# A change to a kernel

A Trainium2 kernel in Tile. Each change is traced through the code before it is run; then its result is given, and at the end why.

## The inputs

From the reference program:

~~~python
D_MODEL = 1024
BATCH = 1
SEQ = 512
DEPTH = 1
D_CONV = 1024
CONV_K = 31
D_RNN = 1280
LRU_HEADS = 16
LRU_BLOCK = D_RNN // LRU_HEADS
LRU_CONV_K = 4
LRU_C = 8.0
D_FF = ((int(math.ceil(8 * D_MODEL / 3)) + 255) // 256) * 256
IN_SPLITS = (2 * D_CONV, D_RNN, D_RNN, D_MODEL, D_MODEL)
D_IN = sum(IN_SPLITS)
EPS = 1e-6
kernel_name = "hybrid_conformer_conv_rglru_gated_block"
_drawn_inputs = setup_inputs
def setup_inputs(seed: int = 0) -> dict:
    key = jax.random.key(seed)
    ks = jax.random.split(key, 32)
    f32 = jnp.float32
    L = DEPTH
    def nrm(k, shape, fan_in, scale=1.0):
        return jax.random.normal(k, shape, f32) * (scale * fan_in ** -0.5)
    def small(k, shape, s=0.02):
        return jax.random.normal(k, shape, f32) * s
    x = jax.random.normal(ks[0], (BATCH, SEQ, D_MODEL), f32)
    a0 = jax.random.uniform(ks[16], (L, D_RNN), f32, 0.9, 0.999)
    lru_lambda = jnp.log(a0) - jnp.log1p(-a0)
    return {
        "x": x,
        "norm1_g": 1.0 + small(ks[1], (L, D_MODEL)),
        "w_in": nrm(ks[2], (L, D_MODEL, D_IN), D_MODEL),
        "b_in": small(ks[3], (L, D_IN)),
        "conv_dw_w": nrm(ks[4], (L, CONV_K, D_CONV), CONV_K),
        "conv_dw_b": small(ks[5], (L, D_CONV)),
        "conv_ln_g": 1.0 + small(ks[6], (L, D_CONV)),
        "conv_ln_b": small(ks[7], (L, D_CONV)),
        "conv_w_out": nrm(ks[8], (L, D_CONV, D_MODEL), D_CONV),
        "conv_b_out": small(ks[9], (L, D_MODEL)),
        "lru_conv_w": nrm(ks[10], (L, LRU_CONV_K, D_RNN), LRU_CONV_K),
        "lru_conv_b": small(ks[11], (L, D_RNN)),
        "lru_wa": nrm(ks[12], (L, LRU_HEADS, LRU_BLOCK, LRU_BLOCK), LRU_BLOCK),
        "lru_ba": small(ks[13], (L, D_RNN)),
        "lru_wx": nrm(ks[14], (L, LRU_HEADS, LRU_BLOCK, LRU_BLOCK), LRU_BLOCK),
        "lru_bx": small(ks[15], (L, D_RNN)),
        "lru_lambda": lru_lambda,
        "lru_w_out": nrm(ks[17], (L, D_RNN, D_MODEL), D_RNN),
        "w_mix_out": nrm(ks[18], (L, D_MODEL, D_MODEL), D_MODEL),
        "norm2_g": 1.0 + small(ks[19], (L, D_MODEL)),
        "ffn_w1": nrm(ks[20], (L, D_MODEL, D_FF), D_MODEL),
        "ffn_w3": nrm(ks[21], (L, D_MODEL, D_FF), D_MODEL),
        "ffn_w2": nrm(ks[22], (L, D_FF, D_MODEL), D_FF),
        "norm_f_g": 1.0 + small(ks[23], (D_MODEL,)),
    }
def setup_inputs(seed=0):
    import zlib
    import numpy as np
    out = dict(_drawn_inputs(seed))
    spreads = {}
    factors = {'norm1_g': 5.179,
     'b_in': 2.971,
     'conv_dw_b': 16.362,
     'conv_ln_g': 40.078,
     'conv_ln_b': 42.212,
     'conv_b_out': 30.379,
     'lru_conv_b': 11.073,
     'lru_ba': 41.321,
     'lru_bx': 35.742,
     'norm2_g': 16.303,
     'norm_f_g': 24.489}
    for name, (base, spread) in spreads.items():
        noise = np.random.default_rng([zlib.crc32(name.encode()), seed]).standard_normal(out[name].shape)
        drawn = base * np.exp(spread * noise) if base else spread * noise
        out[name] = __import__('jax').numpy.asarray(drawn.astype(out[name].dtype))
    for name, factor in factors.items():
        out[name] = (out[name] * factor).astype(out[name].dtype)
    return out
~~~

## The kernel

This version passes the check below. Parts that the changes do not touch are left out, as marked.

~~~python
from contextlib import ExitStack
import concourse.bass as bass
import concourse.tile as tile
from concourse import mybir
from concourse.masks import make_identity
from concourse._compat import with_exitstack
F32 = mybir.dt.float32
F32R = mybir.dt.float32r
AF = mybir.ActivationFunctionType
ALU = mybir.AluOpType
P = 128
T = 512
D = 1024
DC = 1024
DR = 1280
DF = 2816
KC = 31
KL = 4
EPS = 1e-6
LRU_C = 8.0
NH, HB = 16, 80
NT = T // P
ND = D // P
NR = DR // P
NF = DF // P
SLOTS, SHORT, GATES = 59, 5, 6
RAW = 4
HL = 5
AHEAD = 4
WARM = 14
FEW, MANY = 32, 112
LAG = 12
STARTED = ((0, 2, 4), (5, 7, 9, 10))
BEGUN = tuple(k for ks in STARTED for k in ks)
ADDED = tuple(k for k in BEGUN if k)
WIDE = tuple(range(1, 11))
APART = (("b21", 9), ("b21", 10))
SUMS_FROM, SUMS_AHEAD = 7, 3
GATES_AT = 6
SEED_AT = 4
LATE_FIRST, LATE_AHEAD = 4, 2
SUMS_AT, SUMS_STEP, SUMS_LAG, STORE_LAG = 4, 3, 2, 4
ROWS = [
    ("norm1_g", 8), ("lru_lambda", 10), ("b_in", 52), ("lru_ba", 10), ("lru_bx", 10),
    ("conv_dw_b", 8), ("conv_ln_g", 8), ("conv_ln_b", 8), ("conv_b_out", 8), ("lru_conv_b", 10),
    ("norm2_g", 8), ("lru_conv_w", 40), ("conv_dw_w", 248),
]
N_FIRST = 5
def gate_pieces():
    out = []
    for j in range(5):
        lo, hi = P * j, P * (j + 1)
        heads = range(lo // HB, (hi - 1) // HB + 1)
        main, runs, blocks, at = [], [], [], 0
        for h in heads:
            c0, c1 = max(lo, HB * h), min(hi, HB * (h + 1))
            main.append((c0 - lo, c1 - c0, c0 - lo, c1 - c0, h, c0 - HB * h, c0 - HB * h))
            for r0, r1 in ((HB * h, c0), (c1, HB * (h + 1))):
                if r1 > r0:
                    assert r0 // P == (r1 - 1) // P
                    runs.append((at, r1 - r0, r0 // P, r0 % P))
                    blocks.append((at, r1 - r0, c0 - lo, c1 - c0, h, r0 - HB * h, c0 - HB * h))
                    at += r1 - r0
        assert at == (112 if j % 2 else FEW)
        out.append((main, runs, blocks))
    return out
@with_exitstack
def tile_block(ctx, tc, a, out):
    nc = tc.nc
    pool = lambda name, bufs, **k: ctx.enter_context(tc.tile_pool(name=name, bufs=bufs, **k))
    consts = pool("consts", 1)
    raws = pool("raws", RAW)
    hls = pool("hls", HL)
    wsums = pool("wsums", 2)
    psum = pool("psum", 6, space=bass.MemoryType.PSUM)
    psum2 = pool("psum2", 2, space=bass.MemoryType.PSUM)
    def tiles(tag, bufs):
        p_ = pool(tag, bufs)
        return lambda name, dtype=F32: p_.tile([P, T], dtype, tag=tag, name=name)
    longt, shortt, gatet = tiles("long", SLOTS), tiles("short", SHORT), tiles("gate", GATES)
    def pairt(name, dtype=F32R):
        return longt(f"{name}h", dtype), longt(f"{name}l", dtype)
    def bank(name):
        return psum.tile([P, T], F32, tag="mm", name=name)
    def bank2(name):
        return psum2.tile([P, T], F32, tag="cv", name=name)
    vec, act, pe, pool_e = nc.vector, nc.scalar, nc.tensor, nc.gpsimd
    newest = {}
    def sub(eng, o, x, y):
        return eng.tensor_tensor(out=o, in0=x, in1=y, op=ALU.subtract)
    def split_to(h, l, full, eng, copy=act.copy):
        copy(h, full)
        if eng is vec and "tie" in newest:
            with tc.issue_after(newest["tie"]):
                last = sub(eng, l, full, h.bitcast(F32))
        else:
            last = sub(eng, l, full, h.bitcast(F32))
        if eng is pool_e:
            newest["sub"] = last.ins
        return h, l, last
    def split(name, full, eng, p_=None, copy=act.copy):
        p_ = p_ or pairt(name)
        return split_to(*p_, full, eng, copy)[:2]
    chunks = []
    held = {}
    emitted = [0]
    def wchunk(key, src, kt, cols, where="hl", lo=pool_e, after=None):
        chunks.append((key, src, kt, cols, where, lo, after))
    class Later:
        def tensor_tensor(self, **operands):
            self.operands = operands
    class InHalves:
        def tensor_tensor(self, out, in0, in1, op):
            for cs in (slice(0, T), slice(T, 2 * T)):
                last = pool_e.tensor_tensor(out=out[:, cs], in0=in0[:, cs], in1=in1[:, cs], op=op)
            return last
    def emit_chunk(copy=act.copy, lo_by=None):
        if emitted[0] == GATES_AT:
            load_gates()
        key, src, kt, cols, where, lo, after = chunks[emitted[0]]
# ... lines 121 to 125 left out
        else:
            raw = raws.tile([P, 1024], F32, tag="raw", name=f"raw_{key}")
# ... lines 128 to 140 left out
        elif where != "long":
            hl = hls.tile([P, 2, 1024], F32R, tag="hl", name=f"hl_{key}")
# ... lines 143 to 151 left out
    def emit_to(n, copy=act.copy, lo_by=None):
        while emitted[0] < min(len(chunks), n):
            emit_chunk(copy, lo_by)
    def weights(key, ahead=AHEAD):
        i = next(i for i, c in enumerate(chunks) if c[0] == key)
        emit_to(i + 1 + ahead)
        return held.pop(key)
    w_in = a["w_in"][0].rearrange("(k p) n -> p k n", p=P)
    def w_in_chunk(m):
        wchunk(f"in{m}", w_in[:, :, m * P : (m + 1) * P], ND, P)
    GLU, RX, RG, GA, GB = 0, 16, 26, 36, 44
    pieces = gate_pieces()
    dram = ctx.enter_context(tc.tile_pool(name="dram", bufs=1, space=bass.MemoryType.DRAM))
    both = dram.tile([DR, 2 * HB], F32, tag="both", name="both")
    gate_rows = both.rearrange("r (g n) -> r g n", g=2)
    def load_gates():
      with tc.issue_after(newest["load"]):
        for gi, name in enumerate(("lru_wa", "lru_wx")):
            nc.sync.dma_start(gate_rows[:, gi, :], a[name][0].rearrange("h r n -> (h r) n"))
# ... lines 171 to 173 left out
        def load(raw):
            pool_e.memset(raw[:, :512], 0.0)
            v = gate_view(raw[:, :512])
            for ei, blk in ((0, main), (1, blocks)):
                for r, nr, c, ncol, h, hr, hc in blk:
                    at_ = HB * (h + 8 * (j // 5)) + hr
                    nc.sync.dma_start(v[r : r + nr, :, ei, c : c + ncol], gate_rows[at_ : at_ + nr, :, hc : hc + ncol])
        def below(rv, h):
            if j % 5 % 2 == 0:
                x, y_ = (gate_view(v)[:, :, 1, :] for v in (rv, h))
                vec.tensor_copy(y_[FEW : 2 * FEW], x[:FEW])
                sub(pool_e, y_[2 * FEW : 3 * FEW], x[:FEW], y_[:FEW].bitcast(F32))
        wchunk(f"gate{j}", load, 1, 512, after=below)
    ORDER = """u0 u1 rx0 rx1 gb0 rx2 u2 g0 rx3 gb1 g1 u3 rx4 g2 gb2 r0 r1 u4 g3 rx5 rg0 g4 rx6 rg1 r2 r3 u5 g5 rx7
        gb3 rg2 rx8 g6 rg3 u6 r4 r5 g7 rx9 gb4 rg4 u7 g8 r6 r7 rg5 gb5 g9 rg6 gb6 r8 r9 rg7 gb7 ga0 rg8 ga1 rg9
        ga2 ga3 ga4 ga5 ga6 ga7""".split()
    ORDER = [(t.rstrip("0123456789"), int(t.lstrip("abcdefghijklmnopqrstuvwxyz"))) for t in ORDER]
# ... lines 191 to 200 left out
        for hf in range(2):
# ... lines 202 to 205 left out
    class Quartered:
        def __init__(self, name, w, kh, lo, parts=()):
# ... lines 208 to 210 left out
            self.sums = [dram.tile([P, len(kept) * T], F32, tag=f"{name}s_{k}", name=f"{name}s_{k}") for k in range(kh)]
            self.at = {}
            def quarter(n, k):
                if n[0] == "t":
                    return self.sums_at(n, k)
                i, h = int(n[1]) - 1, int(n[2]) - 1
                return w[:, k + kh * i, h * T : (h + 1) * T]
            def chunk(key, of):
                def load(raw_t):
                    for i, q in enumerate(of):
                        nc.sync.dma_start(raw_t[:, i * T : (i + 1) * T], quarter(*q))
                for i, q in enumerate(of):
                    self.at[q] = (f"{name}{key}", i)
                wchunk(f"{name}{key}", load, len(of), T, lo=lo)
# ... lines 225 to 231 left out
        def sums_at(self, n, k, c0=0, c1=T):
            at = T * [n_ for n_ in ("t2", "t1", "t4", "t3") if n_ not in self.parts].index(n)
            return self.sums[k][:, at + c0 : at + c1]
        def order(self):
            return [j for k in range(self.kh) for j in (k, k + self.kh)]
        def get(self, k, *names, ahead=AHEAD):
            out = []
            for n in names:
                if n in self.parts:
                    out.append(self.parts[n][k])
                    continue
                key, i = self.at[n, k]
                if key not in self.loaded:
                    self.loaded[key] = weights(key, ahead)
                h, l = self.loaded[key]
                out.append((h[:, i, :], l[:, i, :]))
            return out
        loaded = {}
        def make_sums(self, k):
            q = [raws.tile([P, 1024], F32, tag="raw", name=f"{self.name}ws{k}_{i}") for i in range(2)]
# ... lines 252 to 266 left out
    KF = NF // 2
    def f_quarter(n, k, w_, c0, c1):
        c, j = 4 * (int(n[1]) - 1), k + KF * (int(n[2]) - 1)
        return w_[:, c + c0 : c + c1, j * P : (j + 1) * P]
    f_raw = {}
    def f_load(n, k, raw=None):
        if raw is None:
            p_, tag = (wsums, "wsum") if n in ("b12", "b22") else (raws, "raw")
            raw = p_.tile([P, 1024], F32, tag=tag, name=f"raw_f{n}_{k}")
        for i, w_ in enumerate((w1, w3)):
            nc.sync.dma_start(raw[:, i * T : (i + 1) * T].rearrange("p (k n) -> p k n", k=4), f_quarter(n, k, w_, 0, 4))
        f_raw[n, k] = raw
    def f_sum(n, k):
        o, x = {"t1": ("b12", "b11"), "t2": ("b12", "b22"), "t3": ("b11", "t2"), "t4": ("b21", "t2")}[n]
        q, y = f_raw[o, k], f_raw[x, k]
        if n == "t3":
            sub(vec, q, y, q)
        elif n == "t4" and k in ADDED:
            pool_e.dma_start(out=q, in_=y, accum_op=ALU.add)
        else:
            vec.tensor_tensor(out=q, in0=q, in1=y, op=ALU.add)
        f_raw[n, k] = q
    def f_chunk(n, k):
        again = k in BEGUN
# ... lines 291 to 304 left out
        def after(rv, h):
            if n == "t1":
                f_sum("t2", k)
                f_sum("t3", k)
            if n == ("t1" if k in ADDED else "b22") and again:
                f_sum("t4", k)
            elif n == "b21" and not again:
                f_sum("t4", k)
# ... lines 313 to 317 left out
    F_PAIRS = list(range(KF))
    F_ORDER = []
    for k, before in zip(F_PAIRS, [None] + F_PAIRS):
# ... lines 321 to 327 left out
    def make_out_sums():
# ... lines 329 to 331 left out
        while todo or sums_due:
# ... lines 333 to 335 left out
            if todo and n >= SUMS_AT and (n - SUMS_AT) % SUMS_STEP == 0:
                k, c = todo.pop(0)
                raw = wsums.tile([P, 1024], F32, tag="wsum", name=f"ows{k}_{c}")
# ... lines 339 to 344 left out
                def sums(raw=raw, k=k, c=c):
                    q11, q12, q21, q22 = (raw[:, 256 * m : 256 * m + 256] for m in range(4))
                    with tc.issue_after(newest["sub"]):
                        sub(pool_e, q22, q22, q12)
                        sub(pool_e, q12, q12, q11)
                        pool_e.tensor_tensor(out=q11, in0=q22, in1=q11, op=ALU.add)
                        sub(pool_e, q21, q21, q11)
                def store(raw=raw, k=k, c=c):
                    with tc.issue_after(newest["load"]):
                        nc.sync.dma_start(
                            outq.sums[k][:, :].rearrange("p (m n) -> p m n", m=4)[:, :, c : c + 256],
                            raw.rearrange("p (m n) -> p m n", m=4),
                        )
# ... lines 358 to 361 left out
    x2_kept = [[dram.tile([P, T], F32, tag=f"x2k{t}{h}", name=f"x2k{t}{h}") for h in range(2)] for t in range(NT)]
    n_rows = sum(n for _, n in ROWS)
    n_first = sum(n for _, n in ROWS[:N_FIRST])
    par = consts.tile([P, n_rows], F32, name="par")
    starts = (0, ROWS[0][1], n_first)
    def row_at(c):
        b = sum(c >= s_ for s_ in starts) - 1
        return b + (c - starts[b]) // P, (c - starts[b]) % P
    at, col, parts = 0, {}, []
# ... lines 371 to 381 left out
    def load_rows(i):
        lo, m, src = parts[i]
        b, r = row_at(lo)
        nc.sync.dma_start(rowt[b][r : r + m, :P], src)
    x_nat = a["x"].rearrange("b (t p) d -> p (b t) d", p=P)
    x_rows = [wsums.tile([P, 2 * T], F32, tag="wsum", name=f"x{t}") for t in range(2)]
    xt = [[v[:, h * T : (h + 1) * T] for h in range(2)] for v in x_rows]
    xt += [[longt(f"x{t}{h}") for h in range(2)] for t in range(2, NT)]
    def load_x(t):
        if t < len(x_rows):
            nc.sync.dma_start(x_rows[t], x_nat[:, t, :])
            return
        for h in range(2):
            nc.sync.dma_start(xt[t][h], x_nat[:, t, h * T : (h + 1) * T])
    eps_t = consts.tile([P, 1], F32, name="eps_t")
    vec.memset(eps_t, EPS)
    warm = consts.tile([P, 1], F32, name="warm")
    act.activation(warm, eps_t, AF.Sqrt)
    ident = consts.tile([P, P], F32, name="ident")
    make_identity(nc, ident)
    ones = consts.tile([P, P], F32, name="ones")
    vec.memset(ones, 1.0)
    onesr = consts.tile([P, P], F32R, name="onesr")
    act.copy(onesr, ones)
    wp = bank2("warm")
    for _ in range(WARM):
# ... lines 408 to 411 left out
    load_rows(first[0])
    def rows_turned(c0, c1, now=True):
        pt = bank2(f"par_ps{c0}")
        for c in range(c0, c1, P):
            m = min(P, c1 - c)
            pe.transpose(pt[:, c - c0 : c - c0 + m], rowt[row_at(c)[0]][:m, :P], ident[:m, :m])
        if now:
            vec.tensor_copy(par[:, c0:c1], pt[:, : c1 - c0])
        return pt
    def pc(name, i):
        return par[:, col[name] + i : col[name] + i + 1]
    def mm3(ps, ws, xs, lo_behind=0):
        n = 3 * len(ws)
        i = 0
        three = [((wh, xh), (wh, xl), (wl, xh)) for (wh, wl), (xh, xl) in zip(ws, xs)]
        if lo_behind:
            his, los = [q[:2] for q in three], [q[2:] for q in three]
            three = [q for k in range(len(ws) + lo_behind) for q in his[k : k + 1] + los[max(0, k - lo_behind) : max(0, k - lo_behind + 1)]]
        for l, r in (q for qs in three for q in qs):
            pe.matmul(ps, l, r, start=i == 0, stop=i == n - 1)
            i += 1
    def w_tiles(key, kt, ahead=AHEAD):
        h, l = weights(key, ahead)
        return [(h[:, k, :], l[:, k, :]) for k in range(kt)]
    stats = consts.tile([P, 3 * NT, 3], F32, name="stats")
    n_stats = [0]
    def rstd_begin(half, junk):
        i = n_stats[0]
        n_stats[0] += 1
        ss, r = stats[:, i, :2], stats[:, i, 2:3]
        act.activation(junk, half, AF.Square, accum_out=ss[:, 0:1])
        vec.tensor_scalar(out=ss[:, 0:1], in0=ss[:, 0:1], scalar1=1.0 / D, scalar2=EPS, op0=ALU.mult, op1=ALU.add)
        return ss, r
    def rstd_end(begun, half, junk):
        ss, r = begun
        act.activation(junk, half, AF.Square, accum_out=ss[:, 1:2])
        act.activation(r, ss[:, 1:2], AF.Sqrt, scale=1.0 / D, bias=ss[:, 0:1])
        vec.reciprocal(r, r)
        return r
    held_banks = {}
    def turn(ps, rows, hf, t, c):
        src = rows[2 * hf + t][c // 4][:, (c % 4) * P : (c % 4 + 1) * P]
        pe.transpose(ps[:, t * P : (t + 1) * P], src, ident)
    def turn_half(name, rows, gname, dest, hf, bk, some=range(ND), full=None):
        cs = slice(hf * 256, hf * 256 + 256)
        for c in some:
            if c in held_banks:
                ps = held_banks.pop(c)
                turn(ps, rows, hf, 1, c)
            else:
                ps = bk[c % len(bk)](f"{name}{hf}{c}")
                for t in range(2):
                    turn(ps, rows, hf, t, c)
            g = pc(gname, c)
            h, l = (v[:, cs] for v in dest[c])
            if full:
                f = full[c][:, cs]
                newest["half"] = act.activation(f, ps[:, :256], AF.Copy, scale=g).ins
                _, _, last = split_to(h, l, f, vec)
                continue
            if c == 0 and hf == 1:
                vec.tensor_scalar(out=h, in0=ps[:, :256], scalar1=g, scalar2=None, op0=ALU.mult)
            else:
                act.activation(h, ps[:, :256], AF.Copy, scale=g)
            last = vec.scalar_tensor_tensor(out=l, in0=ps[:, :256], scalar=g, in1=h.bitcast(F32), op0=ALU.mult, op1=ALU.subtract)
        return last.ins
    def parts_of(pair_tiles, cs=slice(0, T)):
        return [(h[:, cs], l[:, cs]) for h, l in pair_tiles]
    h1p = [pairt(f"h1{c}") for c in range(ND)]
    def norm1_begin(t):
        junk = [shortt(f"n1j{t}{h}") for h in range(2)]
        return rstd_begin(xt[t][0], junk[0]), junk
    def norm1_sums(t):
        ss, r = stats[:, n_stats[0], :2], stats[:, n_stats[0], 2:3]
        n_stats[0] += 1
        junk = [shortt(f"n1j{t}{h}") for h in range(2)]
        act.activation(junk[0], xt[t][0], AF.Square, accum_out=ss[:, 0:1])
        vec.tensor_tensor_reduce(
            out=junk[1], in0=xt[t][1], in1=xt[t][1], scale=1.0 / D, scalar=EPS,
            op0=ALU.mult, op1=ALU.add, accum_out=ss[:, 1:2],
        )
        act.activation(r, ss[:, 0:1], AF.Sqrt, scale=1.0 / D, bias=ss[:, 1:2])
        return r
    def norm1_scaled(t, h, r, eng=vec):
        v = xt[t][h]
        if eng is vec:
            vec.tensor_scalar(out=v, in0=v, scalar1=r, scalar2=None, op0=ALU.mult)
        else:
            act.activation(v, v, AF.Copy, scale=r)
    def norm1_rows(t, between=None, shared=False, begun=None):
        st, junk = begun or norm1_begin(t)
        if between:
# ... lines 504 to 507 left out
        vec.tensor_scalar(out=xt[t][0], in0=xt[t][0], scalar1=r, scalar2=None, op0=ALU.mult)
# ... lines 509 to 515 left out
    HALVES = [slice(0, 256), slice(256, 512)]
    EARLY = 1
    LO_BEHIND = (2, ND)
    EARLY_IN = [(GLU + j + 8 * o) for j in range(EARLY) for o in range(2)]
    early = []
    def early_mm(i, hf):
        m = EARLY_IN[i]
        if hf == 0:
            early.append((m, w_tiles(f"in{m}", ND, 0), bank(f"z{m}")))
        _, ws, ps = early[i]
        mm3(ps[:, HALVES[hf]], ws, parts_of(h1p, HALVES[hf]), LO_BEHIND[i] if hf == 0 else 0)
    c4, c8 = (consts.tile([P, NR], F32, name=n) for n in ("c4", "c8"))
    bh = consts.tile([P, 2, NR], F32, name="bh")
    lru_t = consts.tile([P, 3, NR], F32, name="lru_t")
# ... lines 530 to 533 left out
        vec.tensor_scalar(out=e, in0=lam, scalar1=-1.0, scalar2=None, op0=ALU.mult)
        vec.tensor_tensor(out=ab, in0=lam, in1=e, op=ALU.max)
# ... lines 536 to 538 left out
        vec.tensor_scalar(out=q, in0=ab, scalar1=2.0, scalar2=None, op0=ALU.add)
        vec.reciprocal(q, q)
        vec.tensor_tensor(out=s, in0=q, in1=ab, op=ALU.mult)
        vec.tensor_tensor(out=q, in0=q, in1=s, op=ALU.mult)
        vec.tensor_tensor(out=s2, in0=q, in1=ab, op=ALU.mult)
        n_terms = 9
        vec.tensor_scalar(out=po, in0=s2, scalar1=1.0 / (2 * n_terms - 1), scalar2=None, op0=ALU.mult)
        for k in range(n_terms - 2, 0, -1):
            vec.scalar_tensor_tensor(out=po, in0=po, scalar=1.0 / (2 * k + 1), in1=s2, op0=ALU.add, op1=ALU.mult)
        vec.scalar_tensor_tensor(out=s, in0=po, scalar=1.0, in1=s, op0=ALU.add, op1=ALU.mult)
        vec.tensor_scalar(out=e, in0=e, scalar1=0.0, scalar2=0.5, op0=ALU.max, op1=ALU.mult)
        vec.tensor_tensor(out=cc, in0=e, in1=s, op=ALU.add)
        vec.tensor_scalar(out=c8, in0=cc, scalar1=-LRU_C, scalar2=None, op0=ALU.mult)
        vec.tensor_scalar(out=c4, in0=cc, scalar1=-LRU_C / 2, scalar2=None, op0=ALU.mult)
    ET = mybir.EngineType
    with tc.manual_schedule(engines={ET.PE, ET.Activation, ET.DVE, ET.SP}):
        def turned_first(channels):
            for c in channels:
                held_banks[c] = (bank2 if c == 3 else bank)(f"tx0{c}")
                turn(held_banks[c], xt, 0, 0, c)
# ... lines 559 to 586 left out
        _, ws, ps = early[0]
        for c, (w_, x_) in enumerate(zip(ws, parts_of(h1p, HALVES[1]))):
# ... lines 589 to 597 left out
    h1 = parts_of(h1p)
    def b_in(m):
        return pc("b_in", m)
    ready = {m: ps for m, _, ps in early}
    def in_mm(m):
        if m in ready:
            return ready.pop(m)
        ws = w_tiles(f"in{m}", ND)
        ps = bank(f"z{m}")
        mm3(ps, ws, h1)
        return ps
    u = []
    un = []
    def dw(c, s):
        return pc("conv_dw_w", (KC - 1 - s) * 8 + c)
    def beside():
        tot = None
        for c0 in range(0, 8, 2):
            while len(u) < c0 + 2:
                yield
            cs = (c0, c0 + 1)
            acc = {}
            for c in cs:
                acc[c] = bank2(f"cv{c}")
                act.activation(acc[c], u[c], AF.Identity, scale=dw(c, 0), bias=pc("conv_dw_b", c))
            for s in range(1, KC):
                for c in cs:
                    vec.scalar_tensor_tensor(out=acc[c][:, s:], in0=u[c][:, : T - s], scalar=dw(c, s), in1=acc[c][:, s:], op0=ALU.mult, op1=ALU.add)
                    yield
            for c in cs:
                act.copy(u[c], acc[c])
                yield
        uc = u
        def column_mean(name, tot, scale):
            ps = bank2(f"{name}p")
            for i, v in enumerate(tot):
                pe.matmul(ps, onesr, v, start=i == 0, stop=i == 1)
            act.activation(ps, ps, AF.Copy, scale=scale)
            return ps
        def pause(n):
            for _ in range(n):
                yield
        tot = longt("lnmt")
        vec.tensor_tensor(out=tot, in0=uc[0], in1=uc[1], op=ALU.add)
        for c in range(2, 8):
            yield
            vec.tensor_tensor(out=tot, in0=tot, in1=uc[c], op=ALU.add)
        tot = split("lnms", tot, vec)
        yield from pause(LAG)
        mean = column_mean("lnm", tot, 1.0 / DC)
        yield
        tot = longt("lnvt")
        for c in range(8):
            sub(vec, uc[c], uc[c], mean)
            q = tot if c == 0 else shortt(f"sq{c}")
            act.activation(q, uc[c], AF.Square)
            yield
            if c:
                vec.tensor_tensor(out=tot, in0=tot, in1=q, op=ALU.add)
                yield
        tot = split("lnvs", tot, vec)
        yield from pause(LAG)
        rs = column_mean("lnv", tot, 1.0 / DC)
        act.activation(rs, rs, AF.Sqrt, bias=eps_t)
        vec.reciprocal(rs, rs)
        yield from pause(5)
        for c in range(8):
            vec.tensor_tensor(out=uc[c], in0=uc[c], in1=rs, op=ALU.mult)
            yield
            act.activation(uc[c], uc[c], AF.Silu, scale=pc("conv_ln_g", c), bias=pc("conv_ln_b", c))
            un.append(split(f"un{c}", uc[c], vec))
            yield
    side = beside()
    def run_beside(n):
        for _ in range(n):
            next(side, None)
    def glu(j):
        pv = in_mm(GLU + j)
        run_beside(6 if j > 1 else 0)
        pg = in_mm(GLU + 8 + j)
        sg = shortt(f"sg{j}")
        act.activation(sg, pg, AF.Sigmoid, bias=b_in(GLU + 8 + j))
        uj = longt(f"u{j}")
        vec.scalar_tensor_tensor(out=uj, in0=pv, scalar=b_in(GLU + j), in1=sg, op0=ALU.add, op1=ALU.mult)
        u.append(uj)
        run_beside(6 if j else 0)
    xb, xbp = [], []
    def rx(j):
        ps = in_mm(RX + j)
        act.activation(ps, ps, AF.Identity, bias=b_in(RX + j))
        o = longt(f"xb{j}")
        lw = lambda s: pc("lru_conv_w", (KL - 1 - s) * NR + j)
        act.activation(o, ps, AF.Identity, scale=lw(0), bias=pc("lru_conv_b", j))
# ... lines 691 to 693 left out
        p_ = pairt(f"xb{j}")
# ... lines 695 to 715 left out
    hs = xb
    def gates(j):
# ... lines 718 to 720 left out
        for g in range(2):
# ... lines 722 to 730 left out
            for k, (l, r) in enumerate(mms):
                pe.matmul(ps, l, r, start=k == 0, stop=k == len(mms) - 1)
            banks.append(ps)
        r_, i_ = banks
        th = gatet(f"th{j}")
        act.activation(th, r_, AF.Tanh, scale=0.5, bias=bh[:, 0, j : j + 1])
        act.activation(i_, i_, AF.Tanh, scale=0.5, bias=bh[:, 1, j : j + 1])
        A = gatet(f"ea{j}")
        act.activation(A, th, AF.Exp, scale=c8[:, j : j + 1], bias=c8[:, j : j + 1])
        act.activation(r_, th, AF.Tanh, scale=c4[:, j : j + 1], bias=c4[:, j : j + 1])
        vec.scalar_tensor_tensor(out=r_, in0=A, scalar=1.0, in1=r_, op0=ALU.add, op1=ALU.mult)
        vec.scalar_tensor_tensor(out=xb[j], in0=i_, scalar=1.0, in1=xb[j], op0=ALU.add, op1=ALU.mult)
        vec.tensor_scalar(out=A, in0=r_, scalar1=1.0, scalar2=None, op0=ALU.add)
        vec.scalar_tensor_tensor(out=th, in0=A, scalar=1.0, in1=r_, op0=ALU.add, op1=ALU.mult)
        rec[j] = A, th
    rec = {}
    def recur(j):
        A, m2 = rec.pop(j)
        mu = bank(f"mu{j}")
        act.activation(mu, m2, AF.Sqrt, scale=-0.25)
        vec.tensor_tensor(out=mu, in0=xb[j], in1=mu, op=ALU.mult)
        vec.tensor_tensor_scan(xb[j], A, mu, 0.0, op0=ALU.mult, op1=ALU.add)
    sgb, sga = [None] * 8, [None] * 8
    def sig(base, j, dest, name):
        ps = in_mm(base + j)
        dest[j] = longt(f"{name}{j}")
        act.activation(dest[j], ps, AF.Sigmoid, bias=b_in(base + j))
    y = []
    def rg(j):
        ps = in_mm(RG + j)
        act.activation(ps, ps, AF.Gelu_apprx_tanh, bias=b_in(RG + j))
        vec.tensor_tensor(out=ps, in0=hs[j], in1=ps, op=ALU.mult)
        y.append(split(f"y{j}", ps, vec))
    sums_steps = make_out_sums()
    for kind, j in ORDER:
# ... lines 766 to 786 left out
        ps = bank(f"yb{j}")
        mm3(ps, ws, y)
        vec.tensor_tensor(out=sgb[j], in0=ps, in1=sgb[j], op=ALU.mult)
# ... lines 790 to 795 left out
    for _ in sums_steps:
        pass
    add = lambda o, x, y: vec.tensor_tensor(out=o, in0=x, in1=y, op=ALU.add)
    LO, HI = HALVES
    class Sevenfold:
        def __init__(self, q):
            self.q, self.uv, self.ops, self.rest = q, {}, {}, {}
            self.name, self.kh = q.name, q.kh
        def tile(self, j, make):
            k, i = j % self.kh, j // self.kh
            if i == 0:
                self.uv[k] = longt(f"{self.name}u{k}"), longt(f"{self.name}v{k}")
            for dst, cs in zip(self.uv[k], HALVES):
                make(cs, dst[:, HALVES[i]])
            if i and self.name != "o":
                self.pair(k)
# ... lines 812 to 824 left out
        def others(self, k):
            if k in self.rest:
                return
            ua, va = self.uv[k]
            e = (gatet if self.name == "o" and k < GATES else longt)(f"{self.name}e{k}")
            sub(vec, e[:, HI], ua[:, LO], va[:, LO])
            sub(vec, va[:, LO], va[:, HI], e[:, HI])
            sub(vec, e[:, LO], ua[:, HI], va[:, LO])
            self.rest[k] = e, va
        def product(self, banks, i, x_, w_, start, stop, again=False):
            (xh, xl), (wh, wl) = x_, w_
            ts = slice(i * P, (i + 1) * P)
            for n, (l_, r_) in enumerate(((xh, wh), (xh, wl), (xl, wh))):
                pe.matmul(banks[i], l_[:, ts], r_, start=start and n == 0, stop=stop and n == 2, skip_group_check=again)
        def run(self, sums, begun, end):
            n, kh, get = self.name, self.kh, self.q.get
            quarter = lambda p_, cs: tuple(v[:, cs] for v in p_)
            plus = lambda t, h, b_: add(sums[t][h], b_, sums[t][h])
            late = {}
            def split_late(ks):
                for k in ks:
                    if k < kh and k not in late:
                        self.others(k)
                        e, va = self.rest[k]
                        late[k] = split(f"{n}eb{k}", e, vec), split(f"{n}vb{k}", va, vec)
            r1, r2, r5 = ([bank(f"{n}{r}{i}") for i in range(2)] for r in ("r1", "r2", "r5"))
            for k in range(kh):
                for kk in range(min(kh, k + 1 + SUMS_AHEAD)):
                    self.pair(kk)
                wb21, wb11, wt1 = get(k, "b21", "b11", "t1")
                u_, sp = self.ops[k]
                todo = [(r1, quarter(u_, LO), wb11), (r2, quarter(u_, HI), wb21), (r5, (sp[:, LO], sp[:, HI]), wt1)]
                ends = k == kh - 1
                order = [(r, i) for i in range(2) for r in (0, 1)] + [(2, 0), (2, 1)] if ends else [(r, i) for r in range(3) for i in range(2)]
                for r, i in order:
                    self.product(todo[r][0], i, *todo[r][1:], k == 0, ends)
                    if ends and r == 1:
                        plus(i, 0, r1[i])
                        plus(i, 0, r2[i])
# ... lines 864 to 867 left out
            def second(k, wb22, wt2, wt3):
                split_late(range(k + 1 + LATE_AHEAD))
                e, va = late[k]
                todo = [(r7, quarter(e, HI), wt3), (r1, quarter(va, LO), wt2), (r2, quarter(e, LO), wb22)]
                ends = k == kh - 1
                order = [(r, i) for i in range(2) for r in (1, 2)] + [(0, 0), (0, 1)] if ends else [(r, i) for r in range(3) for i in range(2)]
                for r, i in order:
                    self.product(todo[r][0], i, *todo[r][1:], r != 1 and k == 0, ends, r == 1)
            def third(i, ks, cols=None):
                for dst, cs in cols or [(r1[i], slice(0, T))]:
                    for k in ks:
                        (wh, wl), = get(k, "t4")
                        self.product({i: dst}, i, quarter(late[k][1], HI), (wh[:, cs], wl[:, cs]), False, k == kh - 1, True)
# ... lines 881 to 890 left out
    for n, j in enumerate(mixq.order()):
        ws = w_tiles(f"co{j}", ND)
        ps = bank(f"ya{j}")
        mm3(ps, ws, un)
        o = sga[j]
        vec.scalar_tensor_tensor(out=o, in0=ps, scalar=pc("conv_b_out", j), in1=o, op0=ALU.add, op1=ALU.mult)
        m7.tile(j, lambda cs, dst: add(dst, o[:, cs], yb[j][:, cs]))
        if n == 0:
            mixq.make_sums(3)
    x2 = [[longt(f"x2{t}{h}") for h in range(2)] for t in range(NT)]
    for t in range(NT):
        for h in range(2):
            nc.sync.dma_start(x2[t][h], x_nat[:, t, h * T : (h + 1) * T])
    h2p = []
    for c in range(ND):
        if c < ND // 2:
            both_ = longt(f"h2{c}", F32R)
            h2p.append((both_[:, :256], both_[:, 256:]))
        else:
            h2p.append(pairt(f"h2{c}"))
    h2f = [longt(f"hf{c}") for c in range(ND)]
    xs, turned_banks = [], {}
    def turned_first(q):
        for c0 in (4 * q, 4 * q + 1):
            ps = bank(f"th0{c0}")
            for c, cs in zip((c0, c0 + 2), HALVES):
                turned_banks[c] = ps[:, cs]
                for t in range(2):
                    turn(turned_banks[c], xs, 0, t, c)
        for c in range(4 * q, 4 * q + 4):
            g, ps = pc("norm2_g", c), turned_banks[c]
            h, l = (v[:, LO] for v in h2p[c])
            act.activation(h, ps, AF.Copy, scale=g)
            vec.scalar_tensor_tensor(out=l, in0=ps, scalar=g, in1=h.bitcast(F32), op0=ALU.mult, op1=ALU.subtract)
    def full_first(*channels):
        for c in channels:
            act.activation(h2f[c][:, LO], turned_banks[c], AF.Copy, scale=pc("norm2_g", c))
    def mix_end(second, plus, r1, r2, r7, third):
        sc = [[longt(f"xs{t}{h}") for h in range(2)] for t in range(NT)]
        xs.extend(sc)
        begun = [rstd_begin(x2[t][0], sc[t][0]) for t in range(2)]
        def scaled(t, h):
            r = rstd_end(begun[t], x2[t][h], sc[t][h])
            for i in range(2):
                vec.tensor_scalar(out=sc[t][i], in0=x2[t][i], scalar1=r, scalar2=None, op0=ALU.mult)
                nc.sync.dma_start(x2_kept[t][i][:, :], x2[t][i])
# ... lines 937 to 967 left out
    f_held = {}
    def f_product(ps, k, x_, w_, again=False, ahead=AHEAD, matrices=range(2)):
        if 0 in matrices:
            f_held[w_, k] = weights(f"f{w_}_{k}", ahead)
        apart = (w_, k) in APART
        for i in matrices:
            h, l = f_held[w_, k][i] if apart else f_held[w_, k]
            for c, (xh, xl) in enumerate(x_):
                for m, (lw, rx_) in enumerate(((h, xh), (h, xl), (l, xh))):
                    pe.matmul(
                        ps[:, HALVES[i]], lw[:, 4 * i * (not apart) + c, :], rx_, start=not (again or i or c or m),
                        stop=bool(i and c == 3 and m == 2), skip_group_check=True,
                    )
    def f_wide(banks, k, x_, both_, w_, again=False):
        h, l = weights(f"f{w_}_{k}")
        for i, ps in enumerate(banks):
            for c, (xh, _) in enumerate(x_):
                pe.matmul(ps, h[:, 4 * i + c, :], both_[c], start=c == 0 and not again, stop=False, skip_group_check=True)
                pe.matmul(ps[:, LO], l[:, 4 * i + c, :], xh, start=False, stop=c == 3, skip_group_check=True)
    kept, opened = {}, {}
    a11, a12 = (parts_of(h2p[4 * i : 4 * i + 4], HALVES[0]) for i in range(2))
    def begin(k, ahead=AHEAD):
        opened[k] = bank(f"fr_{k}")
        f_product(opened[k], k, a11, "b11", ahead=ahead)
        kept[k] = longt(f"keep{k}")
        newest["kept"] = act.copy(kept[k], opened[k]).ins
        o7.uv[k] = [longt(f"ou{k}"), None]
    def go_on(k, ahead=AHEAD, matrices=range(2)):
        f_product(opened[k], k, a12, "b21", True, ahead, matrices)
    for k in STARTED[0]:
        begin(k, 0)
    go_on(STARTED[0][0], 0)
    emit_to(emitted[0] + 3)
    f_in = {n: [] for n in ("a22", "s1", "s2", "s3", "s4")}
    f_in["a11"], f_in["a12"] = a11, a12
    def turned_last(c):
        ps = (bank2 if c < ND // 2 else bank)(f"th1{c}")
        for t in range(2):
            turn(ps, xs, 1, t, c)
        f = h2f[c][:, HI]
        newest["half"] = act.activation(f, ps[:, :256], AF.Copy, scale=pc("norm2_g", c)).ins
        if c >= ND // 2:
            h, l = (v[:, HI] for v in h2p[c])
            split_to(h, l, f, vec)
    def f_inputs(k):
        a1, a2 = h2f[k], h2f[k + 4]
        g = [longt(f"hs{k}_{i}") for i in range(2)]
        s1, s2, s3, s4 = (v[:, cs] for v in g for cs in HALVES)
        sub(vec, s1, a2[:, HI], a1[:, HI])
        sub(vec, s3, a1[:, LO], a1[:, HI])
        for o, x, y in ((s2, s3, a2[:, HI]), (s4, a2[:, LO], s2)):
            newest["s"] = vec.scalar_tensor_tensor(out=o, in0=x, scalar=-1.0, in1=y, op0=ALU.mult, op1=ALU.subtract).ins
        s12, s34 = [split(f"hs{k}_{i}", v, vec) for i, v in enumerate(g)]
        for n, p_, cs in (
            ("a22", h2p[k + 4], HI), ("s1", s12, LO), ("s2", s12, HI), ("s3", s34, LO), ("s4", s34, HI),
        ):
            f_in[n].append(tuple(v[:, cs] for v in p_))
    with tc.manual_schedule(engines={ET.PE}):
        for q in range(4):
            for c in (q, q + 4):
                turned_last(c)
            go_on(STARTED[0][1 + q // 2], 0, [q % 2])
# ... lines 1030 to 1034 left out
    def f_out(c, dst, sign=1.0):
        s_ = shortt("sl")
        act.activation(s_[:, LO], c[:, LO], AF.Silu, scale=sign)
        vec.scalar_tensor_tensor(out=dst, in0=c[:, HI], scalar=sign, in1=s_[:, LO], op0=ALU.mult, op1=ALU.mult)
    def f_out_first(k):
        f_out(opened[k], o7.uv[k][0][:, LO])
    for k in STARTED[0]:
        with tc.issue_after(newest["half"]):
            f_out_first(k)
    with tc.manual_schedule(engines={ET.PE}):
        for n, k in enumerate(STARTED[1]):
            begin(k, 0)
            with tc.issue_after(newest["kept"]):
                if n < 2:
                    f_inputs(2 + n)
                with tc.issue_after(newest["s"]):
                    emit_to(emitted[0] + 1 + (n == len(STARTED[1]) - 1))
        for n, k in enumerate(STARTED[1]):
            go_on(k, AHEAD - (n > 1))
            if n:
                f_out_first(STARTED[1][n - 1])
    s1_both, s4_both = ([longt(f"{n}b{c}", F32R) for c in range(4)] for n in ("s1", "s4"))
    def side_by_side(both_, parts_):
        for cs, v in zip(HALVES, parts_):
            pool_e.dma_start(both_[:, cs].bitcast(F32), v.bitcast(F32))
    for both_, parts_ in zip(s1_both, f_in["s1"]):
        side_by_side(both_, parts_)
    seven = {}
    def one_tile(name, k, wide):
        o = shortt(f"{name}_{k}")
        for cs, ps in zip(HALVES, wide):
            act.copy(o[:, cs], ps[:, LO])
            add(o[:, cs], ps[:, HI], o[:, cs])
        return o
    def ffn_product(n, k):
        b_ = seven.setdefault(k, {})
        x_ = {"b11": "a11", "b21": "a12", "b22": "s4", "t1": "s1", "t2": "s2", "t3": "s3", "t4": "a22"}[n]
        r = {"b11": "a", "b21": "b", "b22": "a", "t1": "e", "t2": "a", "t3": "c", "t4": "c"}[n]
        if n == "b22" and k in WIDE:
            f_wide(b_["e"], k, f_in[x_], s4_both, n, True)
            sb = one_tile("sb", k, b_["e"])
            add(sb, b_["us"], sb)
            f_out(sb, o7.uv[k][0][:, HI], -1.0)
            return
        if n == "t1" and k:
            wide = b_["e"] = [bank2(f"fe{i}_{k}") for i in range(2)]
            f_wide(wide, k, f_in[x_], s1_both, n)
            b_["se"] = one_tile("se", k, wide)
            return
        if n in ("b11", "t1"):
            b_[r] = (bank2 if r == "e" else bank)(f"f{r}_{k}")
        if n == "t2" and k in BEGUN:
            b_[r] = bank(f"f{r}_{k}")
            with tc.issue_after(newest["kept"]):
                act.copy(b_[r], kept[k])
        ps = b_[r]
        f_product(ps, k, f_in[x_], n, n not in ("b11", "t1"))
        if n == "t2" and k in WIDE:
            b_["us"] = shortt(f"us_{k}")
            act.copy(b_["us"], ps)
            b_["c"] = ps
        elif n in ("b11", "t2"):
            new = b_["b" if n == "b11" else "c"] = bank(f"f{n}_{k}")
            act.copy(new, ps)
            if n == "b11":
                o7.uv[k] = [longt(f"ou{k}"), None]
        elif n == "t1":
            b_["se"] = shortt(f"se_{k}")
            act.copy(b_["se"], ps)
        elif n == "b22":
            add(ps, ps, b_["se"])
        elif n == "t3":
            newest["added"] = add(b_["se"], ps, b_["se"]).ins
        if n not in ("b11", "t1", "t2"):
            i, cs = {"b21": (0, LO), "b22": (0, HI), "t3": (1, HI), "t4": (1, LO)}[n]
            if o7.uv[k][i] is None:
                o7.uv[k][i] = longt(f"ov{k}")
            f_out(b_["se"] if n == "t3" else ps, o7.uv[k][i][:, cs], -1.0 if n in ("b22", "t3") else 1.0)
        if n == "t4" and k >= SUMS_FROM:
            o7.pair(k - SUMS_FROM)
    with tc.manual_schedule(engines={ET.PE}):
        for n, k in F_ORDER:
            ffn_product(n, k)
            if (n, k) == ("t1", 0):
                f_out_first(STARTED[1][-1])
                for both_, parts_ in zip(s4_both, f_in["s4"]):
                    side_by_side(both_, parts_)
    x2 = [[longt(f"x2b{t}{h}") for h in range(2)] for t in range(NT)]
    gf = pairt("gf", F32)
    o_nat = out.rearrange("b (t p) d -> p (b t) d", p=P)
    def loads():
        for t in range(NT):
            for h in range(2):
                nc.sync.dma_start(x2[t][h], x2_kept[t][h][:, :])
        for h in range(2):
            nc.sync.dma_start(gf[h], a["norm_f_g"][h * T : (h + 1) * T].partition_broadcast(P))
    def finish_begin(t):
        o = [longt(f"of{t}{i}") for i in range(2)]
        jk = [bank(f"jk{t}{i}") for i in range(2)]
        begun = rstd_begin(x2[t][1], jk[0])
        vec.tensor_tensor(out=o[1], in0=x2[t][1], in1=gf[1], op=ALU.mult)
        return o, jk[1], begun
    def finish(t, o, jk, begun, first):
        r = rstd_end(begun, first, jk)
        vec.scalar_tensor_tensor(out=o[0], in0=first, scalar=r, in1=gf[0], op0=ALU.mult, op1=ALU.mult)
        vec.tensor_scalar(out=o[1], in0=o[1], scalar1=r, scalar2=None, op0=ALU.mult)
        for i in (0, 1):
            nc.sync.dma_start(o_nat[:, t, i * T : (i + 1) * T], o[i])
# ... lines 1143 to 1159 left out
        for h_, cs in zip(halves, HALVES):
# ... lines 1161 to 1172 left out
        vec.scalar_tensor_tensor(out=ss[:, 0:1], in0=ss[:, 1:2], scalar=1.0 / D, in1=ss[:, 0:1], op0=ALU.mult, op1=ALU.add)
        vec.tensor_tensor(out=o[0][:, LO], in0=halves[0], in1=gf[0][:, LO], op=ALU.mult)
        rstd_end((ss, r), halves[1], jk[:, HI])
        act.activation(o[0][:, LO], o[0][:, LO], AF.Copy, scale=r)
        vec.scalar_tensor_tensor(out=o[0][:, HI], in0=halves[1], scalar=r, in1=gf[0][:, HI], op0=ALU.mult, op1=ALU.mult)
        nc.sync.dma_start(o_nat[:, 3, :T], o[0])
        act.activation(o[1][:, HI], o[1][:, HI], AF.Copy, scale=r)
        vec.tensor_scalar(out=o[1][:, LO], in0=o[1][:, LO], scalar1=r, scalar2=None, op0=ALU.mult)
        nc.sync.dma_start(o_nat[:, 3, T:], o[1])
    o7.run(x2, loads, out_end)
_INS = [
# ... lines 1184 to 1188 left out
_OUTS = [((1, T, D), "float32")]
def kernel(**inputs):
# ... lines 1191 to 1197 left out
    for name in _INS:
        arr = _np.ascontiguousarray(inputs[name])
        arrays[f"in_{name}_dram"] = arr
        args[name] = nc.dram_tensor(f"in_{name}_dram", arr.shape, _mybir.dt.from_np(arr.dtype), kind="ExternalInput").ap()
    outs = [
        nc.dram_tensor(f"out_{i}_dram", shape, _mybir.dt.from_np(_np.dtype(dtype)), kind="ExternalOutput").ap()
        for i, (shape, dtype) in enumerate(_OUTS)
# ... lines 1205 to 1210 left out
~~~

## The check

Each version is built for the chip and then run in the instruction-level simulator with its race detector on. The run must end, and the outputs must be finite and agree with the reference within bounds. A version can fail by a data race, a semaphore race, a deadlock, NaN or inf, wrong values, a read of memory that it has not written, or a refusal by the build. The simulator fills memory that was never written with NaN and refuses most reads of bytes that still belong to an earlier tile. Tile gives a tile its slot at its first write; tiles of one tag take their slots in the order in which the code first writes them, while other ready work may be reordered; a deadlock over slots is found when the kernel is built.

## Change 1, to the kernel above

~~~diff
--- before.py
+++ after.py
@@ -23,7 +23,7 @@
 ND = D // P
 NR = DR // P
 NF = DF // P
-SLOTS, SHORT, GATES = 59, 5, 6
+SLOTS, TWINS, SHORT, GATES = 43, 8, 5, 6
 RAW = 4
 HL = 5
 AHEAD = 4
@@ -33,7 +33,7 @@
 STARTED = ((0, 2, 4), (5, 7, 9, 10))
 BEGUN = tuple(k for ks in STARTED for k in ks)
 ADDED = tuple(k for k in BEGUN if k)
-WIDE = tuple(range(1, 11))
+WIDE = tuple(range(11))
 APART = (("b21", 9), ("b21", 10))
 SUMS_FROM, SUMS_AHEAD = 7, 3
 GATES_AT = 6
@@ -78,6 +78,10 @@
         p_ = pool(tag, bufs)
         return lambda name, dtype=F32: p_.tile([P, T], dtype, tag=tag, name=name)
     longt, shortt, gatet = tiles("long", SLOTS), tiles("short", SHORT), tiles("gate", GATES)
+    twins = pool("twin", TWINS)
+    def twint(name, dtype=F32R):
+        v = twins.tile([P, 2, T], dtype, tag="twin", name=name)
+        return v[:, 0, :], v[:, 1, :], v
     def pairt(name, dtype=F32R):
         return longt(f"{name}h", dtype), longt(f"{name}l", dtype)
     def bank(name):
@@ -477,7 +481,7 @@
         return last.ins
     def parts_of(pair_tiles, cs=slice(0, T)):
         return [(h[:, cs], l[:, cs]) for h, l in pair_tiles]
-    h1p = [pairt(f"h1{c}") for c in range(ND)]
+    h1p = [twint(f"h1{c}")[:2] for c in range(ND)]
     def norm1_begin(t):
         junk = [shortt(f"n1j{t}{h}") for h in range(2)]
         return rstd_begin(xt[t][0], junk[0]), junk
@@ -665,7 +669,7 @@
             vec.tensor_tensor(out=uc[c], in0=uc[c], in1=rs, op=ALU.mult)
             yield
             act.activation(uc[c], uc[c], AF.Silu, scale=pc("conv_ln_g", c), bias=pc("conv_ln_b", c))
-            un.append(split(f"un{c}", uc[c], vec))
+            un.append(split(f"un{c}", uc[c], vec, twint(f"un{c}")[:2]))
             yield
     side = beside()
     def run_beside(n):
@@ -753,7 +757,7 @@
     sgb, sga = [None] * 8, [None] * 8
     def sig(base, j, dest, name):
         ps = in_mm(base + j)
-        dest[j] = longt(f"{name}{j}")
+        dest[j] = (gatet if base == GA and j >= 8 - GATES else longt)(f"{name}{j}")
         act.activation(dest[j], ps, AF.Sigmoid, bias=b_in(base + j))
     y = []
     def rg(j):
@@ -846,7 +850,8 @@
                     if k < kh and k not in late:
                         self.others(k)
                         e, va = self.rest[k]
-                        late[k] = split(f"{n}eb{k}", e, vec), split(f"{n}vb{k}", va, vec)
+                        p_ = twint if n == "mx" else pairt
+                        late[k] = split(None, e, vec, p_(f"{n}eb{k}")[:2]), split(None, va, vec, p_(f"{n}vb{k}")[:2])
             r1, r2, r5 = ([bank(f"{n}{r}{i}") for i in range(2)] for r in ("r1", "r2", "r5"))
             for k in range(kh):
                 for kk in range(min(kh, k + 1 + SUMS_AHEAD)):
@@ -908,7 +913,7 @@
             h2p.append((both_[:, :256], both_[:, 256:]))
         else:
             h2p.append(pairt(f"h2{c}"))
-    h2f = [longt(f"hf{c}") for c in range(ND)]
+    h2f = [(gatet if c < GATES else longt)(f"hf{c}") for c in range(ND)]
     xs, turned_banks = [], {}
     def turned_first(q):
         for c0 in (4 * q, 4 * q + 1):
@@ -982,7 +987,7 @@
         h, l = weights(f"f{w_}_{k}")
         for i, ps in enumerate(banks):
             for c, (xh, _) in enumerate(x_):
-                pe.matmul(ps, h[:, 4 * i + c, :], both_[c], start=c == 0 and not again, stop=False, skip_group_check=True)
+                pe.matmul(ps.rearrange("p (m n) -> p m n", m=2), h[:, 4 * i + c, :], both_[c], start=c == 0 and not again, stop=False, skip_group_check=True)
                 pe.matmul(ps[:, LO], l[:, 4 * i + c, :], xh, start=False, stop=c == 3, skip_group_check=True)
     kept, opened = {}, {}
     a11, a12 = (parts_of(h2p[4 * i : 4 * i + 4], HALVES[0]) for i in range(2))
@@ -998,6 +1003,7 @@
         begin(k, 0)
     go_on(STARTED[0][0], 0)
     emit_to(emitted[0] + 3)
+    f_both = {"t1": [], "b22": []}
     f_in = {n: [] for n in ("a22", "s1", "s2", "s3", "s4")}
     f_in["a11"], f_in["a12"] = a11, a12
     def turned_last(c):
@@ -1017,7 +1023,10 @@
         sub(vec, s3, a1[:, LO], a1[:, HI])
         for o, x, y in ((s2, s3, a2[:, HI]), (s4, a2[:, LO], s2)):
             newest["s"] = vec.scalar_tensor_tensor(out=o, in0=x, scalar=-1.0, in1=y, op0=ALU.mult, op1=ALU.subtract).ins
-        s12, s34 = [split(f"hs{k}_{i}", v, vec) for i, v in enumerate(g)]
+        both_ = [twint(f"hs{k}_{i}") for i in range(2)]
+        s12, s34 = [split(None, v, vec, p_[:2]) for v, p_ in zip(g, both_)]
+        f_both["t1"].append(both_[0][2][:, :, LO])
+        f_both["b22"].append(both_[1][2][:, :, HI])
         for n, p_, cs in (
             ("a22", h2p[k + 4], HI), ("s1", s12, LO), ("s2", s12, HI), ("s3", s34, LO), ("s4", s34, HI),
         ):
@@ -1053,12 +1062,6 @@
             go_on(k, AHEAD - (n > 1))
             if n:
                 f_out_first(STARTED[1][n - 1])
-    s1_both, s4_both = ([longt(f"{n}b{c}", F32R) for c in range(4)] for n in ("s1", "s4"))
-    def side_by_side(both_, parts_):
-        for cs, v in zip(HALVES, parts_):
-            pool_e.dma_start(both_[:, cs].bitcast(F32), v.bitcast(F32))
-    for both_, parts_ in zip(s1_both, f_in["s1"]):
-        side_by_side(both_, parts_)
     seven = {}
     def one_tile(name, k, wide):
         o = shortt(f"{name}_{k}")
@@ -1071,14 +1074,14 @@
         x_ = {"b11": "a11", "b21": "a12", "b22": "s4", "t1": "s1", "t2": "s2", "t3": "s3", "t4": "a22"}[n]
         r = {"b11": "a", "b21": "b", "b22": "a", "t1": "e", "t2": "a", "t3": "c", "t4": "c"}[n]
         if n == "b22" and k in WIDE:
-            f_wide(b_["e"], k, f_in[x_], s4_both, n, True)
+            f_wide(b_["e"], k, f_in[x_], f_both[n], n, True)
             sb = one_tile("sb", k, b_["e"])
             add(sb, b_["us"], sb)
             f_out(sb, o7.uv[k][0][:, HI], -1.0)
             return
-        if n == "t1" and k:
+        if n == "t1" and k in WIDE:
             wide = b_["e"] = [bank2(f"fe{i}_{k}") for i in range(2)]
-            f_wide(wide, k, f_in[x_], s1_both, n)
+            f_wide(wide, k, f_in[x_], f_both[n], n)
             b_["se"] = one_tile("se", k, wide)
             return
         if n in ("b11", "t1"):
@@ -1117,8 +1120,6 @@
             ffn_product(n, k)
             if (n, k) == ("t1", 0):
                 f_out_first(STARTED[1][-1])
-                for both_, parts_ in zip(s4_both, f_in["s4"]):
-                    side_by_side(both_, parts_)
     x2 = [[longt(f"x2b{t}{h}") for h in range(2)] for t in range(NT)]
     gf = pairt("gf", F32)
     o_nat = out.rearrange("b (t p) d -> p (b t) d", p=P)
~~~

### Trace

1. Hunks in order.
- Constants: `SLOTS` 59→43, new `TWINS` 8, `WIDE` gains k=0.
- New pool `twin`, tiles `[P, 2, T]` F32R; `twint` returns two halves and the whole.
- `h1p`, `un`, the `mx` instance's `late` pairs and the `hs` pairs move from tag `long` to tag `twin`.
- `sig`: sga 2..7 move to tag `gate`. `h2f` 0..5 move to tag `gate`.
- `f_wide`: the output is viewed as `[P, 2, 256]`, the moving operand is `both_[c]` from `f_both`.
- `s1_both`, `s4_both` and their GpSimd DMAs go.
- `ffn_product` t1 and b22 at k=0 take the wide path.

2. Space. Old `long`: 59 × 2048 = 120832 bytes per partition. New: 43 × 2048 = 88064, plus 8 × 4096 = 32768, total 120832. The sum is unchanged, so the fit is unchanged.

3. Types and calls. `h1p = [twint(...)[:2] ...]` gives two 2-D views. `split(name, full, eng, p_=None...)` receives the tuple fourth, and `split_to(*p_, ...)` unpacks two. `pairt(...)[:2]` is still two items. `h.bitcast(F32)` on a view is what `turn_half` already does on `v[:, cs]`. The name None is unused once `p_` is truthy.

4. Twin slots: generations of eight. h1 takes 8; un 8; late for mx has 4 ks × 2 = 8 (D split in halves of 4); hs 4 × 2 = 8. Does any generation wait on something that waits on it?
- un after h1: un0's `act.copy` needs an h1 slot, freed by the last `in_mm`, ga7. ga7's matmuls need weights, h1 and a `mm` bank, none of which needs un. This region is outside the printed manual blocks, so ga7 and its sigmoid can pass a waiting copy.
- sga 2..7 need gate slots, freed by `recur`; `ORDER` has g9, then r8 and r9, all before ga2. Six sga tiles fit six slots.
- late after un: `split_late` is in `run`, after the `co` loop, and un is read only by `mm3(ps, ws, un)` there. The release comes first.
- hs after late: `f_inputs` is traced after the mix run, whose `third` is the last reader of late.
No cycle. Whether the instance is named "mx" lies in an omitted line; if it were not, late would fall to `long`, where step 6 finds room.

5. Gate slots. sga 2..7 end in the co loop (`o = sga[j]`, then `m7.tile`). h2f 0..5 are first written by `full_first` or `turned_last`, after it. h2f's last reader is `f_inputs`; `o7.others`, with `k < GATES`, writes its six `e` tiles after that. Three generations of six, in order.

6. Long slots, now 43.
- While h1 lives: old 59 − 16 = 43 for the rest, the same. Near rg9: u 8, y 20, sgb 8, sga 2, one xb, and up to 3 layer-norm tiles, 42.
- mix_end: x2 8, xs 8, h2p 4 + 8 = 12, h2f 2, three keep and three ou: 36.
- Feed-forward: the old kernel also held hs 16 and the side-by-side tiles 8 in 59, leaving 35; now 43.
- Final run, where the old code had all 59 and the new has 43: uv at most 11 × 2 = 22. ops: `u_` is a pair and `sp` one tile cut LO/HI, about 3 per k, at most four ks at a time, 12. x2b 8 and gf 2. Sum 44, one over.
 Is that a deadlock? `product` for k reads only ops[k], written earlier, so PE frees 3 slots without anything waiting behind. The 44th tile waits, then gets its slot.
- Second part: each late k turns ua and va (2) into eb and vb (4). With three or four ks open, 22 + 8 + 10 = 40, plus a passing `e` for k ≥ 6: 41. After eb goes, vb 22 + 10 + eight `of` tiles = 40.
 `pair`, the call of `begun` and the first `split_late` are left out, so the margin cannot be closed exactly. The printed lines show waits that PE alone resolves.

7. `f_wide` operands. `both_[0][2][:, :, LO]` is h[0:256] then l[0:256] of s12; s1 = (h LO, l LO) of s12. `both_[1][2][:, :, HI]` is s34's second half; s4 is `(s34, HI)`. The old tile was `[h | l]` in 256 + 256 columns. The output `(m n)`, m=2, puts h's product in columns 0..255 and l's in 256..511: the same layout. Shapes `[128,2,256]` on both sides, 512 fp32 columns, one 2 KiB bank, contiguous in PSUM. Partitions come from dim 0 and the plane step is within the partition, as the Trainium skill's SBUF page demands of an operand. `start=c == 0 and not again` covers the whole bank on the first matmul; the LO product then adds. Flags are unchanged.

8. Who writes the bytes? `split(None, v, vec, p_[:2])` writes both planes by ScalarE and VectorE on the same tile as the 3-D view, so the matmul's dependency is tracked on it. The removed DMAs took with them only waits for their own copies. `f_both` appends in the same call as `f_in`, so index c agrees. It is defined before any `f_inputs` call; inputs 2 and 3 come in the `STARTED[1]` loop, before t1(0).

9. k=0 wide. t1(0): banks fe0_0 and fe1_0 take both `cv` slots; `se` is copied. t2(0): 0 is in BEGUN, so bank `a` is filled from kept[0]; 0 in WIDE gives `us` and `b_["c"] = ps`. b22(0): accumulates on `e` with `again`, then sb = both halves + us. Narrow value: t2 + b22 + se; wide: t2 + (t1 + b22). Equal, and the sign −1.0 is the same. t3: needs `se` and `c`, both set.
 Does the order hold for k=0? The narrow path also needed t1 and t2 before b22 (`add(ps, ps, b_["se"])`, copy of `c` before the accumulation). Could t1(1) come before b22(0), with both `cv` banks taken? For k=1 and 2 the same loop would already have hung; the `F_ORDER` body is partly left out, so a special case for k=0 cannot be excluded. Weights: index `4 * i + c` equals `f_product`'s, as APART names only b21.

10. Short tiles at k=0: se, us, sl, sb, as for k=1. `f_out_first(STARTED[1][-1])` after t1(0) adds one sl, within five. Earlier `cv` users, `turned_last` c < 4, are already read by then.

11. Weighing. No race, uninitialised read or illegal operand was found. The remaining risks are a slot cycle in the final run with 43 long slots, and the unseen feed-forward order at k=0. The riskiest new access is the strided moving operand `both_[0][2][:, :, LO]`; the line `s12, s34 = [split(None, v, vec, p_[:2]) ...]` writes both its planes beforehand. The forecast is that the version passes, with a slot deadlock as the likeliest alternative.

Verdict before the run: it passes the check (chance of passing: 80 in 100).

### Result

The version passed the check. It also gave the right result on a Trainium2 chip.

## Why change 1 passed

A near version deadlocked:

~~~text
DeadlockException: Deadlock detected!
Tile sga3_2887 (needed by I-2888, InstActivation from kernel.py::761) is waiting for a slot of tag 'long' of pool 'long' (bufs=40); all of that tag's slots are held by lnmt_2853, sga0_2670, sga1_2756, sga2_2845, sgb0_683, sgb1_940, sgb2_1177, sgb3_1755, sgb4_2155, sgb5_2414, sgb6_2531, sgb7_2628, u0_457, u1_533, u2_818, u3_1055, u4_1278, u5_1629, u6_2020, u7_2282, y0h_1403, y0l_1404, y1h_1535, y1l_1536, y2h_1799, y2l_1800, y3h_1939, y3l_1940, y4h_2198, y4l_2199, y5h_2371, y5l_2372, y6h_2488, y6l_2489, y7h_2587, y7l_2588, y8h_2715, y8l_2716, y9h_2802, y9l_2803.
[cut]
~~~

From that version to this one:

~~~diff
--- before.py
+++ after.py
@@ -24,5 +24,5 @@
 NR = DR // P
 NF = DF // P
-SLOTS, TWINS, SHORT, GATES = 40, 8, 5, 6
+SLOTS, TWINS, SHORT, GATES = 43, 8, 5, 6
 RAW = 4
 HL = 5
@@ -758,5 +758,5 @@
     def sig(base, j, dest, name):
         ps = in_mm(base + j)
-        dest[j] = longt(f"{name}{j}")
+        dest[j] = (gatet if base == GA and j >= 8 - GATES else longt)(f"{name}{j}")
         act.activation(dest[j], ps, AF.Sigmoid, bias=b_in(base + j))
     y = []
~~~

The near version ran out of `long` slots at the end of `ORDER`, before `un` exists. The near version's message lists all 40 holders: `lnmt`, `sga0` to `sga2`, eight `sgb`, eight `u` and 20 `y` tiles, with `sga3` waiting. The build found that none could leave. `sga` and `sgb` are read only after the loop. So is `y`, by `mm3(ps, ws, y)`; what kept those matmuls from running ahead of `sga3` is not in the printed lines. `u` waits on the layer norm, and `lnmt` on `split("lnms", tot, vec)`, whose pair takes two more `long` slots. That the pair stood behind `sga3` in the tag's order is likely; the message does not print it.

Two lines differ. `dest[j] = (gatet if base == GA and j >= 8 - GATES else longt)(...)` leaves only `sga0` and `sga1` in `long`, so the lasting holders are 20 + 8 + 8 + 2 = 38. `lnmt` and its pair make 41, and `SLOTS` is 43. By this count that line alone, with 40 slots, would still lack one; with 43 slots and all eight `sga` in `long`, the holders alone come to 44 (both not run). The six moved tiles fit `GATES` = 6 because `r8` and `r9`, which empty the `gate` slots, precede `ga2` in `ORDER`.

The rule, from the check's description and the message: a tag's slots go in the order of first writes, and a full tag with no possible release is a build-time deadlock. The old kernel had all `sga` in `long` too, with 59 slots that also held h1.

The trace in hindsight. The forecast was right. Step 6 decided it with step 4: 8 + 20 + 8 + 2 + 1 + 3 = 42 of 43 near `rg9`, and six `sga` in six `gate` slots after `r8` and `r9`. The near version's holder list confirms `u`, `y`, `sgb`, the first `sga` tiles and `lnmt`; it shows no `xb` tile and no `lnms` pair.



Some steps rested on left-out lines or a guess: step 4 on the name "mx", step 6 on `pair` and the start of `run` for the final 44 against 43, step 8 on the order of `f_inputs` 0 and 1, step 9 on `F_ORDER`. The pass settles that no slot cycle exists in the final run and that the wide path at k=0 fits the unseen order. It does not show the peak of 44 to be exact.

To carry over. When a change shrinks a tag's slot count, list by name the tiles that cannot be released at the most crowded point, add the slots that the next releasing step itself must take, and check that tiles moved to another tag find its earlier holders released before them in code order.
